# A change to a kernel

A Trainium2 kernel in raw Bass. Each change is traced through the code before it is run; then its result is given, and at the end why.

## The inputs

From the reference program:

~~~python
D_MODEL = 1024
BATCH = 1
SEQ = 512
DEPTH = 1
NSA_HEADS = 8
NSA_KV_GROUPS = 2
NSA_HPG = NSA_HEADS // NSA_KV_GROUPS
NSA_HEAD_DIM = 64
CMP_BLOCK = 32
CMP_STRIDE = 16
CMP_HIDDEN = 256
SLC_BLOCK = 64
SLC_COUNT = 16
WINDOW = 512
Q_BLOCK = 128
ROPE_THETA = 500000.0
ROPE_DIM = NSA_HEAD_DIM // 4
RET_HEADS = 4
RET_HEAD_DIM = 128
RET_CHUNK = 128
RET_ROT_BASE = 10000.0
MLP_HIDDEN = 4 * D_MODEL
NORM_EPS = 1e-6
NEG = -1e30
BIG = 1e30
NSA_Q_W = NSA_HEADS * NSA_HEAD_DIM
NSA_KV_W = NSA_KV_GROUPS * NSA_HEAD_DIM
RET_W = RET_HEADS * RET_HEAD_DIM
IN_SIZES = (NSA_Q_W, NSA_KV_W, NSA_KV_W, NSA_KV_W, NSA_KV_W, NSA_KV_W, NSA_KV_W, 3 * NSA_HEADS,
            RET_W, RET_W, RET_W, RET_W, D_MODEL, D_MODEL)
IN_WIDTH = sum(IN_SIZES)
DEPTH_2 = 2
N_A_LAYERS = DEPTH_2 // 2
N_B_LAYERS = DEPTH_2 - N_A_LAYERS
MLSTM_HEADS = 8
MLSTM_QK_DIM = D_MODEL // 2 // MLSTM_HEADS
MLSTM_V_DIM = D_MODEL // MLSTM_HEADS
MLSTM_CHUNK = 64
MLSTM_IN = sum(MLSTM_SPLITS)
D_FF = 2816
def setup_inputs(seed=0):
    out = dict(first_inputs(seed))
    for name, value in second_inputs(seed + 1).items():
        if name != "x":
            out[name + "_2"] = value
    return out
def setup_inputs(seed=0):
    import zlib
    import numpy as np
    out = dict(_drawn_inputs(seed))
    spreads = {}
    factors = {'cmp_pos_k': 8.0}
    for name, (base, spread) in spreads.items():
        noise = np.random.default_rng([zlib.crc32(name.encode()), seed]).standard_normal(out[name].shape)
        drawn = base * np.exp(spread * noise) if base else spread * noise
        out[name] = __import__('jax').numpy.asarray(drawn.astype(out[name].dtype))
    for name, factor in factors.items():
        out[name] = (out[name] * factor).astype(out[name].dtype)
    return out
~~~

## The kernel

This version passes the check below. Parts that the changes do not touch are left out, as marked.

~~~python
from contextlib import ExitStack
import numpy as np
import concourse.bass as bass
from concourse import mybir
F32, F32R = mybir.dt.float32, mybir.dt.float32r
BF16, I32 = mybir.dt.bfloat16, mybir.dt.int32
ACT = mybir.ActivationFunctionType
ALU = mybir.AluOpType
AX_X = mybir.AxisListType.X
P = 128
S = 512
D = 1024
KT = D // P
TT = S // P
SLOT = KT * 256
# ... lines 16 to 18 left out
HD, HQ, KV = 64, 8, 2
# ... lines 20 to 40 left out
        self.sem = sem
# ... lines 42 to 48 left out
    half, rot = 8, 16
# ... lines 50 to 67 left out
    at, off = {}, 0
    for k, v in c.items():
        at[k] = (off, off + v.shape[1])
# ... lines 71 to 88 left out
    f.update(mqk=(4, [(KT, 256)]), mg=(1, [(KT, 128)]), mv=(4, [(4, 512)]), mo=(4, [(4, 512)]), mout=(4, [(4, 512)]))
# ... lines 90 to 109 left out
        half = a.shape[0] // 2
# ... lines 111 to 148 left out
def build(nc, io, at):
    top = ExitStack()
    with top:
        def sb(ctx, name, shape, dt=F32):
            return ctx.enter_context(nc.sbuf_tensor(name, shape, dt))
        def tally(name):
            return Tally(top.enter_context(nc.semaphore(name)))
        raw = [sb(top, f"w_raw{r}", [P, SLOT]) for r in range(2)]
# ... lines 157 to 160 left out
            a_plain = sb(same, "a_plain", [P, KT, S])
        a_hi = sb(top, "a_hi", [P, KT, S], F32R)
# ... lines 163 to 201 left out
        bank = [top.enter_context(nc.psum_tensor(f"bank{i}", [P, 512], F32)) for i in range(8)]
        def cst(name):
            return const[:, at[name][0]:at[name][1]]
        ident = cst("ident")
        raw_loaded = [tally(f"raw_loaded{r}") for r in range(2)]
        hi_ready, lo_ready, hi_half_ready = (tally(n) for n in ("hi_ready", "lo_ready", "hi_half_ready"))
        first_half_in, second_half_in, lo_half_ready = tally("first_half_in"), tally("second_half_in"), tally("lo_half_ready")
# ... lines 209 to 219 left out
        gains_in, weights_in = tally("gains_in"), tally("weights_in")
        positions_in, den_ready = (tally(n) for n in ("positions_in", "den_ready"))
        scaled, updated, split_hi_done, split_lo_done = (tally(n) for n in ("scaled", "updated", "split_hi_done", "split_lo_done"))
        turned, turned_out, turned_hi = tally("turned"), tally("turned_out"), tally("turned_hi")
# ... lines 224 to 229 stand in the diff
        gap_ready, decay_ready, head_gated, weighted = (tally(n) for n in ("gap_ready", "decay_ready", "head_gated", "weighted"))
        act_step, dve_step, pe_step, pool_step = (tally(n) for n in ("act_step", "dve_step", "pe_step", "pool_step"))
        rows_stored = tally("rows_stored")
        key_bias_in = [tally(f"key_bias_in{n}") for n in range(3)]
        cmp_pe, cmp_dve, cmp_act, tables_dve, tables_act = (tally(n) for n in ("cmp_pe", "cmp_dve", "cmp_act", "tables_dve", "tables_act"))
        swapped, decays_in = [tally(f"swapped{n}") for n in range(5)], [tally(f"decays_in{r}") for r in range(2)]
        rotated, second_in = tally("rotated"), tally("second_in")
# ... lines 237 to 245 left out
        stream = {"slot": 0, "turn": 0}
        spare_w = [big_halves[3][:, n * SLOT:(n + 1) * SLOT] for n in range(2)]
        third_w = [a_lo[:, 4 * n:4 * n + 4, :].rearrange("p k s -> p (k s)") for n in range(2)]
        def ring_of(spec, nxt, b, slot, m):
# ... lines 250 to 253 left out
            turn = 1 if m["eager"] and not m["third"] and isinstance(b, int) and b > spec.blocks else 0
            return [x[(slot + m["turn"] + turn) % 2] for x in (w_hi, w_lo)]
        def load(eng, spec, b, slot, q):
            n = spec.forms[q][0] * spec.forms[q][1]
            src = spec.packed[b, :, 0:n] if isinstance(b, int) else spec.packed[bass.ds(b, 1), :, 0:n].rearrange("o p n -> (o p) n")
            eng.dma_start(raw[slot][:, 0:n], src).then_inc(raw_loaded[slot].sem, 16)
# ... lines 260 to 263 left out
        def loads(eng, spec, nxt, m):
            def one(b, q):
                eng.wait_ge(lo_ready.sem, m["lo"] + b - 1)
# ... lines 267 to 274 left out
            if nxt is not None:
                for b in range(min(2, nxt.blocks)):
                    e = spec.blocks + b
                    eng.wait_ge(lo_ready.sem, m["lo"] + e - 1)
# ... lines 279 to 281 left out
        def hi_part(act, spec, nxt, b, q, m, half=None):
# ... lines 283 to 289 left out
            if beyond:
                before += 16 * len(range(q, spec.blocks, 2))
                turn = 1
            else:
                turn = b // 2 + 1 if isinstance(b, int) else m["i"] + 2
            act.wait_ge(raw_loaded[slot].sem, before + 16 * turn)
# ... lines 296 to 302 left out
            act.activation(dst[0][:, cols], raw[slot][:, cols], ACT.Copy).then_inc(hi_half_ready.sem if half == 0 else hi_ready.sem, 1)
        def lo_part(dve, spec, nxt, b, q, m, half=None):
# ... lines 305 to 310 left out
            if half == 0:
                dve.wait_ge(hi_half_ready.sem, m["hi_half"] + 1)
            else:
                dve.wait_ge(hi_ready.sem, m["hi"] + b + 1)
            cols = columns_of(n, half)
            if (nxt if beyond else spec).stacked:
                w, src = (x[:, 0:n].rearrange("p (k c) -> p k c", c=P)[:, :, P // 2:P] for x in (dst[0], raw[slot]))
# ... lines 318 to 327 stand in the diff
                    "up": updated.n, "shi": split_hi_done.n, "slo": split_lo_done.n, "i": 0}
        def finish(spec):
            for b in range(spec.blocks):
                slot = (stream["slot"] + b) % 2
                raw_loaded[slot].n += 16
            stream["slot"] = (stream["slot"] + spec.blocks) % 2
            for t in (hi_ready, lo_ready, products_done):
                t.n += spec.blocks
        def none(eng, b, slot, m):
            pass
        def split_between(eng, spec, nxt, m, part, early, late, ahead, crossed=False):
# ... lines 339 to 355 left out
            for b in range(first, n):
                early(eng, b, slot(b % 2), m)
                if n > 1 and b + 2 <= n and not ((crossed or m["third_ahead"]) and b == 0):
                    part(eng, spec, nxt, b + 2, b % 2, m)
# ... lines 360 to 365 stand in the diff
            return pe.matmul(out, w[1], x[0], start=False, stop=last)
        def run(*stages):
            uses = {e for s in stages for e in s}
# ... lines 369 to 401 left out
        def dense(name, chunks, early_dve=none, late_dve=none, early_act=none, late_act=none, tile_ready=None,
                  ahead_dve=next_weights, ahead_act=next_weights, between=None, halves=None, halved=False):
# ... lines 404 to 406 left out
            between = between or {}
# ... lines 408 to 413 left out
            def tensor(pe):
                def begin(b, q):
                    if not (halved and b < 2):
                        pe.wait_ge(lo_ready.sem, m["lo"] + b + 1)
# ... lines 418 to 445 left out
                        pe.wait_ge(hi_ready.sem, m["hi"] + 1)
# ... lines 447 to 457 left out
                        pe.wait_ge(lo_ready.sem, m["lo"] + 1)
# ... lines 459 to 493 left out
                def by_chunk(b, q, first=False):
                    slot, ring, sets = begin(b, q)
                    n = 0
                    for c in range(len(sets)):
                        for k in range(len(sets[c])):
                            if first and (b, n) in between:
                                between[b, n](pe)
                            if first and halved and b == 1 and c == 0 and k in (0, len(sets[c]) // 2):
                                pe.wait_ge(*((lo_half_ready.sem, 2) if k == 0 else (lo_ready.sem, m["lo"] + 2)))
# ... lines 503 to 533 left out
                        by_chunk(i * 2, 0)
                        by_chunk(i * 2 + 1, 1)
            finish(spec)
            evacuated.n += spec.blocks
# ... lines 538 to 544 stand in the diff
            tiles, width = spec.forms[0]
            def rows(fn):
                def early(eng, b, slot, m):
                    if fn is None or slot == m["slot"]:
                        return
                    g = (b - 1) // 2 if isinstance(b, int) else m["i"]
                    for t in range(TT):
                        if t < TT - 1:
                            eng.wait_ge(rows_done.sem, m["rows"] + g * (TT - 1) + t + 1)
                        else:
                            eng.wait_ge(products_done.sem, m["prod"] + 2 * g + 2)
                        fn(eng, g, t).then_inc(rows_out.sem, 1)
# ... lines 557 to 559 left out
            def scalar(act):
                split_between(act, spec, nxt, m, hi_part, rows(evac_act), late_act, next_weights)
            def vector(dve):
                split_between(dve, spec, nxt, m, lo_part, rows(evac_dve), late_dve, next_weights)
# ... lines 564 to 575 stand in the diff
                            x = [a[:, t * P:(t + 1) * P] for a in xs[q * tiles + k]]
                            w = [ring[(slot + m["turn"]) % 2][:, k * width:(k + 1) * width] for ring in (w_hi, w_lo)]
                            last = three_products(pe, bank[4 + t][:, 0:width], x, w, q == 0 and k == 0,
                                                  q == 1 and k == tiles - 1)
# ... lines 580 to 591 left out
        a_tiles = [(a_hi[:, k, :], a_lo[:, k, :]) for k in range(KT)]
# ... lines 593 to 601 left out
        def add_square(dve, k, b_sq, b_sum, dst, tiles):
            dve.wait_ge(squared.sem, b_sq + k + 1)
            if k == 0:
                dve.tensor_copy(dst[:, :], tiles[0][:, :]).then_inc(summed.sem, 1)
            else:
                dve.wait_ge(summed.sem, b_sum + k)
                dve.tensor_tensor(dst[:, :], dst[:, :], tiles[k % 2][:, :], ALU.add).then_inc(summed.sem, 1)
        def column_sums(pe, col, src, first, last):
            for t in range(TT):
                ins = pe.matmul(bank[7][:, col + t:col + t + 1], src[:, t * P:(t + 1) * P], mean_of[:, 0:1],
                                start=first and t == 0, stop=last and t == TT - 1)
            return ins
        def spread(pe, dst, col):
            for t in range(TT):
                ins = pe.matmul(dst[:, t * P:(t + 1) * P], col[:, t:t + 1].broadcast_to([P, P]), ident, start=True, stop=True)
            return ins
        def high(act, k, vec, src=xT):
            act.activation(a_hi[:, k, :], src[:, k, :], ACT.Copy, scale=vec(k)).then_inc(split_hi_done.sem, 1)
# ... lines 620 to 674 left out
                dve.wait_ge(halves_done.sem if last else products_done.sem, m["half"] + KT // 4 if last else m["prod"] + b + 1)
# ... lines 676 to 718 left out
        def rows_post(name, y, post, xs, ready, low_bank, add, pre, ahead_act=next_weights, ahead_dve=next_weights,
                      with_tile=None, turn_x=False, keep=None):
# ... lines 721 to 746 left out
                    sp.wait_ge(lo_ready.sem, m["lo"] + b - 1)
                    load(sp, spec, b, (slot0 + b) % 2, 0)
                sp.wait_ge(lo_ready.sem, m["lo"] + 3)
# ... lines 750 to 752 left out
                    sp.wait_ge(lo_ready.sem, m["lo"] + 4)
# ... lines 754 to 790 left out
                    pe.wait_ge(lo_ready.sem, m["lo"] + b + 1)
# ... lines 792 to 807 left out
                        pe.wait_ge(lo_ready.sem, m["lo"] + q + 3)
# ... lines 809 to 894 left out
            def take(dve, g, t):
                if add:
                    y_done(dve, g, t)
                    part = rows_of(y, t, g)
                    dve.tensor_tensor(part, as_tiles((first_banks, second_banks)[g][t]), part, ALU.add).then_inc(y_taken.sem, 1)
# ... lines 900 to 1000 left out
        def first_tiles():
# ... lines 1002 to 1064 left out
            def ahead_dve(dve, second_block):
# ... lines 1066 to 1070 left out
                def low_half(b, half):
                    dve.wait_ge((hi_half_ready, hi_ready)[half].sem, (0, LEAD)[half] + b + 1)
                    cols = columns_of(SLOT, half)
                    dve.tensor_tensor(w_lo[b][:, cols], raw[b][:, cols], w_hi[b][:, cols].bitcast(F32),
                                      ALU.subtract).then_inc((lo_half_ready, lo_ready)[half].sem, 1)
# ... lines 1076 to 1109 left out
                pe_root(pe)
            squared.n += KT
            summed.n += KT
            split_hi_done.n += KT
# ... lines 1114 to 1119 stand in the diff
                                                          between={(1, 7): end_of_first, (1, 11): in_second}, halved=True)
        def scaled_to(dst, scale=1.0):
            def early(dve, b, slot, m):
                dve.wait_ge(products_done.sem, m["prod"] + b + 1)
                for c in range(2):
                    out, src = dst[:, bass.ds(b * 2 + c, 1), :], bank[2 * slot + c][:, None, :]
                    if scale == 1.0:
                        ins = dve.tensor_tensor(out, src, inv[:, None, :], ALU.mult)
                    else:
                        ins = dve.scalar_tensor_tensor(out, src, scale, inv[:, None, :], ALU.mult, ALU.mult)
                ins.then_inc(evacuated.sem, 1)
            return early
        def copy_to(dst):
            def early(dve, b, slot, m):
                dve.wait_ge(products_done.sem, m["prod"] + b + 1)
                for c in range(2):
                    ins = dve.tensor_copy(dst[:, bass.ds(b * 2 + c, 1), :], bank[home(b, slot, m) + c][:, None, :])
                ins.then_inc(evacuated.sem, 1)
            return early
        def add_to(dst):
            def early(dve, b, slot, m):
                dve.wait_ge(products_done.sem, m["prod"] + b + 1)
                for c in range(2):
                    y = dst[:, bass.ds(b * 2 + c, 1), :]
                    ins = dve.tensor_tensor(y, bank[2 * slot + c][:, None, :], y, ALU.add)
                ins.then_inc(evacuated.sem, 1)
            return early
        def scaled_by(dst, scale):
            def early(dve, b, slot, m):
                dve.wait_ge(products_done.sem, m["prod"] + b + 1)
                for c in range(2):
                    ins = dve.tensor_scalar(dst[:, bass.ds(b * 2 + c, 1), :], bank[2 * slot + c][:, None, :], scale, None, ALU.mult)
                ins.then_inc(evacuated.sem, 1)
# ... lines 1153 to 1157 left out
        def rope_tables(work, pos_i, freq, cos, sin):
            ang, turns, rest = work
            a0 = at["angles"][0]
            b_a, b_d = tables_act.n, tables_dve.n
            def dve_part(dve):
# ... lines 1163 to 1178 left out
                dve.wait_ge(tables_dve.sem, b_d + 1)
# ... lines 1180 to 1182 left out
            def act_part(act):
                act.wait_ge(tables_dve.sem, b_d + 1)
                act.activation(sin[:, :], rest[:, :], ACT.Sin).then_inc(tables_act.sem, 1)
                act.wait_ge(tables_dve.sem, b_d + 2)
                act.activation(cos[:, :], turns[:, :], ACT.Sin).then_inc(tables_act.sem, 1)
                act.wait_ge(tables_act.sem, b_a + 1)
                act.activation(sin[:, :], sin[:, :], ACT.Copy, scale=const[:, a0 + freq + 1:a0 + freq + 2]).then_inc(tables_act.sem, 1)
# ... lines 1190 to 1201 stand in the diff
            groups = G * pairs
# ... lines 1203 to 1213 stand in the diff
                return 2 * (TT * (u // G) + sum(len(x) for x in GROUPS[:u % G]))
            def score_bank(u, e):
                return bank[(2 if u % 2 and u >= EARLY else 6 if u % 2 else 0) + e]
            def column(x, u, r, e):
                return x[u % 3][:, 2 * r + e:2 * r + e + 1]
            def steps(first, end, step):
                for s in range(first, end):
                    step(s, lambda lead: s - lead if 0 <= s - lead < groups else None)
            def last_of(u):
                return u is not None and u % G == G - 1
            def score(pe, u):
# ... lines 1225 to 1235 left out
                if u >= 2:
                    pe.wait_ge(max_ready.sem, b_m + 2 * (u - 1))
                for i, w, at in members(u):
                    for e in range(2):
                        last = pe.matmul(out[e][:, at:at + w], q[heads[e], i * P:(i + 1) * P], k[heads[e], 0:w],
                                         start=at == 0, stop=not causal and (i, at) == GROUPS[u % G][-1])
                if causal:
                    for i, w, at in members(u):
                        for e in range(2):
# ... lines 1245 to 1265 stand in the diff
                        rows = slice(64 * e, 64 * e + 64)
                        last = pe.matmul(out[rows, j * P:S], vals[:, j, rows], turned_keys(p, e, j),
                                         start=j == 0 and not (together and p == 1),
                                         stop=j == TT - 1 and not (together and p == 0))
                last.then_inc(out_ready.sem, 1)
# ... lines 1271 to 1285 left out
            def maximum(dve, u):
                if bias_ready is not None and u % G == 0:
                    dve.wait_ge(*bias_ready(u // G))
                dve.wait_ge(scores_ready.sem, b_s + u + 1)
                if u >= 3:
                    dve.wait_ge(probs_turned.sem, b_t + 2 * u - 4)
                for e in range(2):
# ... lines 1293 to 1295 left out
                    last.then_inc(max_ready.sem, 1)
            def weigh(dve, u):
# ... lines 1298 to 1301 left out
                for r, (i, w, at) in enumerate(members(u)):
                    for e in range(2):
                        x, scale = prob(u, e)[:, at:at + w], column(row_sum, u, r, e)
                        if factor is None:
                            ins = dve.tensor_scalar(x, x, scale, None, ALU.mult)
                        else:
                            ins = dve.tensor_scalar(x, x, scale, factor(n, e, i), ALU.mult, ALU.mult)
                        ins.then_inc(weighted.sem, 1)
            def take(dve, u):
                n, p = u // G, u // G % 2
                if together and p == 0:
                    return
# ... lines 1314 to 1329 stand in the diff
                for e in range(2):
                    act.wait_ge(max_ready.sem, b_m + 2 * u + e + 1)
# ... lines 1332 to 1349 stand in the diff
                    copy(act, unit(LAG))
                if unit(0) is not None:
                    exponential(act, unit(0))
            def scalar(act):
                steps(EARLY, groups + LAG + 1, lambda s, unit: step_of_act(act, s, unit))
            def begin_act(act):
                act.activation(warm[:, :], one[:, :], ACT.Exp)
                steps(0, EARLY, lambda s, unit: step_of_act(act, s, unit))
# ... lines 1358 to 1365 stand in the diff
        def region(off, *shape):
            x = shared[:, off:off + int(np.prod(shape))]
            if len(shape) == 1:
# ... lines 1369 to 1371 left out
        def first_projections(o, vg, gate, tables, first_attention):
            qk, rqk = big_tiles(0), big_tiles(2)
# ... lines 1374 to 1379 left out
            probs_t = big[3][:, 3072:4096].rearrange("p (g s) -> p g s", g=KV)
            work = [big_tiles(3)[:, n, :] for n in range(3)]
            cos, sin = (big_tiles(3)[:, n, :] for n in (4, 5))
# ... lines 1383 to 1413 left out
            def rotate_one(dve, n):
# ... lines 1415 to 1417 left out
                rotate(dve, x, y, cos, sin).then_inc(rotated.sem, 1)
# ... lines 1419 to 1621 left out
        def nsa(o, vg, gate, ready, free):
            qk = big_tiles(0)
# ... lines 1624 to 1626 left out
            def finish(dve, n, out):
                dst = o[:, n // 2, :]
                return dve.tensor_tensor(dst, out[:, :], dst, ALU.add)
# ... lines 1630 to 1634 left out
        def retention(o, tables, sigs):
            qk = big_tiles(2)
            vg = big[3][:, 0:TT * 2 * RH * RD].rearrange("p (t g n) -> p t g n", t=TT, g=2)
            cat_hi, cat_lo = big_tiles(0, dt=F32R), big_tiles(1, dt=F32R)
            swapped_q, swapped_k = big_tiles(0, 4, 4), big_tiles(1, 4, 4)
# ... lines 1640 to 1645 left out
            def transfers(pool):
                pool.wait_ge(out_ready.sem, b_att)
# ... lines 1648 to 1654 left out
            def split_act(act):
                act.wait_ge(out_done.sem, b_done)
                for k in range(4):
                    act.activation(cat_hi[:, k, :], o[:, k, :], ACT.Copy).then_inc(split_hi_done.sem, 1)
# ... lines 1659 to 1661 left out
                    dve.tensor_tensor(cat_lo[:, k, :], o[:, k, :], cat_hi[:, k, :].bitcast(F32), ALU.subtract).then_inc(split_lo_done.sem, 1)
            rotated.n += 2
            split_hi_done.n += 4
# ... lines 1665 to 1676 stand in the diff
            b_s, b_w, b_o, b_od = scores_ready.n, weighted.n, out_ready.n, out_done.n
            b_hg, b_r, b_t, b_th, b_to, b_rows, b_a = head_gated.n, root_ready.n, turned.n, turned_hi.n, turned_out.n, rows_out.n, act_step.n
            score_order, score_at = (0, 1, 3, 2), {0: (4, 0), 1: (5, 0), 3: (5, 384), 2: (6, 0)}
            turn_bank = [bank[b] for b in (4, 5, 6, 4)]
# ... lines 1681 to 1683 left out
            def scores(pe, n, tiles):
                if n == 0:
                    pe.wait_ge(rotated.sem, b_rot + 2)
                    pe.wait_ge(rows_out.sem, b_rows)
                pe.wait_ge(weighted.sem, b_w + TT * n)
                for j in tiles:
                    pe.matmul(score_tile(j), qk[:, 4 + n, j * P:(j + 1) * P], qk[:, n, j * P:S], start=True, stop=True).then_inc(scores_ready.sem, 1)
            def values(pe, n):
                pe.wait_ge(weighted.sem, b_w + TT * (n + 1))
                pe.wait_ge(out_done.sem, b_od + n)
# ... lines 1694 to 1697 left out
                last.then_inc(out_ready.sem, 1)
            def turn(pe, n):
# ... lines 1700 to 1705 left out
            def weigh(dve, n, first, last):
                dve.wait_ge(decays_in[n % 2].sem, 16 * (n // 2 + 1))
                if n >= 2:
                    dve.wait_ge(out_ready.sem, b_o + n - 1)
# ... lines 1710 to 1719 left out
            def gate(dve, n):
                dve.wait_ge(out_done.sem, b_od + n + 1)
# ... lines 1722 to 1726 left out
            def low_turned(dve, n):
                dve.wait_ge(turned_hi.sem, b_th + n + 1)
                dve.tensor_tensor(cat_lo[:, 4 + n, :], turn_bank[n][:, :], cat_hi[:, 4 + n, :].bitcast(F32), ALU.subtract).then_inc(turned_out.sem, 1)
            def take(act, n):
                act.wait_ge(out_ready.sem, b_o + n + 1)
                act.activation(h[n][:, :, :], bank[7][:, :].rearrange("p (t d) -> p t d", d=RD), ACT.Copy)
                for i in range(TT):
                    last = act.activation(total[:, i * P:(i + 1) * P], bank[7][:, i * P:(i + 1) * P], ACT.Square, accum_out=ssq[:, n, i:i + 1])
                last.then_inc(out_done.sem, 1)
            def roots(act, r):
                x = slice(2 * r, 2 * r + 2)
                act.wait_ge(out_done.sem, b_od + 2 * r + 2)
# ... lines 1739 to 1884 left out
        def mlp(rows, spare, h_hi, h_lo, b_sum, ready):
# ... lines 1886 to 1930 left out
                first = {"vector": lambda dve: dve.tensor_tensor(final_pre[:, :], gains[:, 2 * KT:3 * KT], gains[:, 3 * KT:4 * KT], ALU.mult)}
# ... lines 1932 to 1987 left out
        def mlstm(ctx, b_sum, ready, rows, spare):
# ... lines 1989 to 2015 left out
            def v_rows(dve, g, t):
# ... lines 2017 to 2020 left out
            stages.append(dense("mqk", two_chunks(a_tiles), scaled_to(qk), x_update, tile_ready=ready, ahead_act=root_act,
                                ahead_dve=root_dve, between={(0, "end"): mean_pe, (1, 4): root_pe}))
            b_a, b_d, b_p, b_st = act_step.n, dve_step.n, pe_step.n, rows_stored.n
            sig_begin, sig_log, sig_end = log_sigmoid(lf[:, :], t1[:, :], t2[:, :], b_a, b_d)
            def gate_bias(dve, b, slot, m):
# ... lines 2026 to 2033 left out
            def gate_sums(dve, b, slot, m):
# ... lines 2035 to 2047 left out
            def gate_exps(act, b, slot, m):
                if b == 0:
                    sig_log(act)
                elif b == 1:
                    act.wait_ge(dve_step.sem, b_d + 2)
# ... lines 2053 to 2060 stand in the diff
                pe.wait_ge(evacuated.sem, b_e)
                for t in range(TT):
                    pe.transpose(bank[0][:, t * MH:(t + 1) * MH], ig[:, t * P:(t + 1) * P], ident[0:MH, 0:MH])
                pe.wait_ge(act_step.sem, b_a + 2)
# ... lines 2065 to 2079 left out
            b_s, b_w, b_o, b_od, b_n = scores_ready.n, weighted.n, out_ready.n, out_done.n, den_ready.n
            b_g, b_x, b_hg, b_r = gap_ready.n, decay_ready.n, head_gated.n, root_ready.n
            b_t, b_th, b_to = turned.n, turned_hi.n, turned_out.n
# ... lines 2083 to 2090 left out
            def turn_bank(n):
                return bank[7 if n % 2 == 0 else 4]
# ... lines 2093 to 2095 left out
            def rows_move(pool):
                pool.wait_ge(dve_step.sem, b_d + 2)
# ... lines 2098 to 2114 left out
            def values(pe, n):
                pe.wait_ge(weighted.sem, b_w + PER * (n // 2) + PER - 1 + n % 2)
                pe.wait_ge(out_done.sem, b_od + n)
# ... lines 2118 to 2121 left out
                last.then_inc(out_ready.sem, 1)
# ... lines 2123 to 2125 left out
                pe.wait_ge(lo_ready.sem, m["lo"] + b + 1)
# ... lines 2127 to 2301 left out
            def take(act, n):
                act.wait_ge(den_ready.sem, b_n + n + 1)
                for b in range(2):
                    act.activation(h[n][:, 2 * b:2 * b + 2, :], outs[b][:, :, 0:MV], ACT.Copy)
                for i in range(TT):
                    last = act.activation(total[:, i * MV:(i + 1) * MV], outs[i // 2][:, i % 2, 0:MV], ACT.Square, accum_out=ssq[:, n, i:i + 1])
                last.then_inc(out_done.sem, 1)
# ... lines 2309 to 2424 left out
                            dve.wait_ge(halves_done.sem, m["half"] + ((b + 1) // 2 if isinstance(b, int) else m["i"] + 1))
# ... lines 2426 to 2465 left out
        def fox(y, begin, small):
                gT = y
                with ExitStack() as inner:
                    kT, qT = big_tiles(1), big_tiles(2)
                    v = big[3][:, 0:TT * FH * FD].rearrange("p (t n) -> p t n", t=TT)
                    with ExitStack() as tmp:
# ... lines 2472 to 2486 left out
                        b_a, b_d = act_step.n, dve_step.n
                        sig_begin, sig_log, sig_end = log_sigmoid(lf[:, :], t1[:, :], t2[:, :], b_a, b_d)
                        def gate_bias(dve, b, slot, m):
# ... lines 2490 to 2495 left out
                        def gate_sums(dve, b, slot, m):
# ... lines 2497 to 2501 left out
                        def gate_logs(act, b, slot, m):
# ... lines 2503 to 2516 left out
                        def first_bias_rows(pool):
                            pool.wait_ge(dve_step.sem, b_d + 2)
                            pool.dma_start(io["row_scratch"][:, :], t1[:, :]).then_inc(rows_stored.sem, 16)
                            pool.wait_ge(rows_stored.sem, b_row + 16)
                            bias_rows(pool, 0)
                            bias_rows(pool, 1)
# ... lines 2523 to 2530 stand in the diff
                            for c in range(2):
                                ins = act.activation(gT[:, b * 2 + c, :], bank[2 * slot + c][:, :], ACT.Sigmoid)
                            ins.then_inc(evacuated.sem, 1)
# ... lines 2534 to 2536 left out
                def finish(dve, n, out):
                    return dve.tensor_tensor(gT[:, n, :], out[:, :], gT[:, n, :], ALU.mult)
# ... lines 2539 to 2542 left out
                def next_bias_rows(pool):
                    for n in range(2, FH // 2):
                        if n == 2:
                            pool.wait_ge(evacuated.sem, b_evac + 4)
                        if n >= 3:
                            pool.wait_ge(max_ready.sem, b_max + 2 * 3 * (n - 1))
                        bias_rows(pool, n)
                for n in range(FH // 2):
                    key_bias_in[bias_loaded(n)[0]].n += 32
                b_hi, b_lo, b_done = split_hi_done.n, split_lo_done.n, out_done.n
                def split_high(act):
                    for k in range(KT):
                        act.wait_ge(out_done.sem, b_done + k + 1)
                        act.activation(a_hi[:, k, :], gT[:, k, :], ACT.Copy).then_inc(split_hi_done.sem, 1)
                def split_low(dve, tiles):
                    for k in tiles:
                        dve.wait_ge(split_hi_done.sem, b_hi + k + 1)
                        dve.tensor_tensor(a_lo[:, k, :], gT[:, k, :], a_hi[:, k, :].bitcast(F32), ALU.subtract).then_inc(split_lo_done.sem, 1)
                def prob(u, e):
                    if u == 2:
                        return fx_probs_t[2][:, e, :]
                    return (sq + y_part + [a_plain[:, r, :] for r in (4, 5)])[2 * (u % 3) + e]
                attend, begin_act, begin_dve, ahead_pe = attention(
                    FH // 4, lambda n: qT[:, n, :], lambda n: kT[:, n, :], lambda n: v[:, :, n * P:(n + 1) * P], (evacuated.sem, evacuated.n + 3), None, finish, False,
                    fx_probs_t, prob, (evacuated.n + 4, rows_out.n, cmp_dve.n),
                    lambda n, e, i: bias_tile(n)[:, e, 0:(i + 1) * P], bias_ready, True, lambda dve: split_low(dve, range(KT - 1)))
                def begin_high(act):
                    act.wait_ge(rows_stored.sem, b_row + 16)
                    begin_act(act)
                def begins(begin):
                    return lambda eng, b, slot, m: begin(eng) if b == 2 else None
                stage = dense(
                    "fq", two_chunks(a_tiles), scaled_by(qT, float(FD) ** -0.5), begins(begin_dve), none, begins(begin_high),
                    between={(3, 3): ahead_pe(0), (3, 5): ahead_pe(1), (3, 10): ahead_pe(2), (3, 13): ahead_pe(3)})
# ... lines 2577 to 2581 left out
                return stages + more, begin, lambda pool: pool.wait_ge(out_ready.sem, b_out)
        y = big_tiles(0)
        o, vg, gate = region(0, 4, S), region(5120, TT, 280), region(6240, TT, GATES)
        tables = [region(6336 + S * n, S) for n in range(2)]
        sigs = [work4[:, 0:2, :], work4[:, 2:4, :], region(5120, 2, S), region(5120 + 2 * S, 2, S)]
        stages = first_projections(o, vg, gate, tables, lambda *args: nsa(o, vg, gate, *args))
# ... lines 2588 to 2614 left out
    packed, at, decay = shape_constants()
# ... lines 2616 to 2637 left out
~~~

## The check

Each version is built for the chip and then run in the instruction-level simulator with its race detector on. The run must end, and the outputs must be finite and agree with the reference within bounds. A version can fail by a data race, a semaphore race, a deadlock, NaN or inf, wrong values, a read of memory that it has not written, or a refusal by the build. The simulator fills memory that was never written with NaN and refuses most reads of bytes that still belong to an earlier tile.

## Change 1, to the kernel above

~~~diff
--- before.py
+++ after.py
@@ -224,6 +224,7 @@
         keys_staged = tally("keys_staged")
         scores_ready, max_ready, probs_ready = (tally(n) for n in ("scores_ready", "max_ready", "probs_ready"))
         probs_turned, probs_copied, out_ready, out_done = (tally(n) for n in ("probs_turned", "probs_copied", "out_ready", "out_done"))
+        last_copied = tally("last_copied")
         bias_row_in = [tally(f"bias_row_in{r}") for r in range(2)]
         bias_row_used = tally("bias_row_used")
         logits_ready = tally("logits_ready")
@@ -318,10 +319,9 @@
                 dve.tensor_tensor(w, src, w.bitcast(F32), ALU.subtract).then_inc(lo_ready.sem, 1)
                 return
             ins = dve.tensor_tensor(dst[1][:, cols], raw[slot][:, cols], dst[0][:, cols].bitcast(F32), ALU.subtract)
-            if half != 0:
-                ins.then_inc(lo_ready.sem, 1)
+            ins.then_inc(lo_half_ready.sem if half == 0 else lo_ready.sem, 1)
         def marks():
-            return {"slot": stream["slot"], "turn": stream["turn"], "eager": False, "third": False, "crossed": False, "third_ahead": False, "shift": 0, "raw": [t.n for t in raw_loaded], "hi": hi_ready.n, "lo": lo_ready.n, "hi_half": hi_half_ready.n,
+            return {"slot": stream["slot"], "turn": stream["turn"], "eager": False, "third": False, "crossed": False, "third_ahead": False, "shift": 0, "raw": [t.n for t in raw_loaded], "hi": hi_ready.n, "lo": lo_ready.n, "hi_half": hi_half_ready.n, "lo_half": lo_half_ready.n,
                     "prod": products_done.n, "evac": evacuated.n, "rows": rows_done.n, "rowsout": rows_out.n,
                     "part": part_ready.n, "pused": part_used.n, "gelu": gelu_ready.n, "tap": tapped.n, "hid": hid_ready.n, "first": first_out.n,
                     "sq": squared.n, "sum": summed.n, "mixed": mixed.n, "half": halves_done.n, "hout": half_out.n,
@@ -360,6 +360,9 @@
                 late(eng, b, slot(b % 2), m)
         def next_weights(eng, second_block):
             second_block()
+        def next_halves(eng, second_block):
+            for half in range(2):
+                second_block(half)
         def three_products(pe, out, w, x, first, last):
             pe.matmul(out, w[0], x[0], start=first, stop=False)
             pe.matmul(out, w[0], x[1], start=False, stop=False)
@@ -538,7 +541,7 @@
             if len(chunks[-1]) > 1:
                 halves_done.n += spec.blocks // 2
             return {"sync": sync, "scalar": scalar, "vector": vector, "tensor": tensor}
-        def dense_rows(name, evac_dve=None, evac_act=None, late_dve=none, late_act=none, between=None, xs=None, tile_ready=None):
+        def dense_rows(name, evac_dve=None, evac_act=None, late_dve=none, late_act=none, between=None, xs=None, tile_ready=None, halved=False):
             spec, nxt, m = specs[name], after(name), marks()
             between = between or {}
             xs = xs or a_tiles
@@ -564,12 +567,17 @@
             def tensor(pe):
                 def use(b, q):
                     slot = (m["slot"] + q) % 2
-                    pe.wait_ge(lo_ready.sem, m["lo"] + b + 1)
+                    if halved and b == 0:
+                        pe.wait_ge(lo_half_ready.sem, m["lo_half"])
+                    else:
+                        pe.wait_ge(lo_ready.sem, m["lo"] + b + 1)
                     g = b // 2
                     for t in range(TT):
                         if q == 0:
                             pe.wait_ge(rows_out.sem, m["rowsout"] + g * TT + (t + 1 - TT))
                         for k in range(tiles):
+                            if halved and (b, t, k) == (0, 0, tiles // 2):
+                                pe.wait_ge(lo_ready.sem, m["lo"] + 1)
                             if tile_ready is not None and b < 2 and t == 0:
                                 for ready in tile_ready(q * tiles + k):
                                     pe.wait_ge(*ready)
@@ -1114,6 +1122,7 @@
             split_lo_done.n += KT
             pool_step.n += 3
             hi_half_ready.n += 2
+            lo_half_ready.n += 2
             for t in (inputs_in[1], inputs_in[3], gains_in):
                 t.n += 16
             return {"sync": sync, "gpsimd": gpsimd, "tensor": warm_up}, constants, dict(ahead_act=ahead_act, ahead_dve=ahead_dve, tile_ready=halves_ready(b_hi, b_lo),
@@ -1190,12 +1199,16 @@
             tables_act.n += 3
             tables_dve.n += 2
             return dve_part, act_part
-        def rotate(dve, x, swapped_x, cos, sin):
+        def rotated_parts(dve, x, swapped_x, cos, sin):
             like = list(x.shape)
             dve.tensor_tensor(x, x, cos[:, None, :].broadcast_to(like), ALU.mult)
             dve.tensor_tensor(swapped_x, swapped_x, sin[:, None, :].broadcast_to(like), ALU.mult)
+        def rotated_sum(dve, x, swapped_x):
             dve.drain()
             return dve.tensor_tensor(x, x, swapped_x, ALU.add)
+        def rotate(dve, x, swapped_x, cos, sin):
+            rotated_parts(dve, x, swapped_x, cos, sin)
+            return rotated_sum(dve, x, swapped_x)
         def attention(turns_n, q_of, k_of, v_of, ready, factor, finish, together, lent, prob, free, bias_of, bias_ready=None, causal=False, ends=None):
             GROUPS = (((0, 0), (1, P)), ((2, 0),), ((3, 0),))
             G, LAG, EARLY, pairs = len(GROUPS), 3, 4, 2 * turns_n
@@ -1203,11 +1216,14 @@
             probs_t = [lent[0:2], lent[2:4]]
             def turned_keys(p, e, j):
                 return probs_t[p][e][:, j, j * P:S] if j < 3 else probs_t[p][e][:, 1, 0:P]
-            turn_bank, out_bank = bank[4:6], (bank[7], bank[6])
+            out_bank = (bank[7], bank[6])
             b_s, b_m, b_p = scores_ready.n, max_ready.n, probs_ready.n
             b_n, b_t, b_c, b_o, b_d = weighted.n, probs_turned.n, probs_copied.n, out_ready.n, out_done.n
             b_e, b_ro, b_cd = free
+            b_l = last_copied.n
             heads = [slice(64 * e, 64 * e + 64) for e in range(2)]
+            def output(n):
+                return out_bank[(n // 2 + 1) % 2 if together else n % 2]
             def members(u):
                 return [(i, (i + 1) * P, at) for i, at in GROUPS[u % G]]
             def parts_until(u):
@@ -1245,21 +1261,29 @@
                             last = pe.matmul(out[e][:, at + i * P:at + w], ident_b[:, :], bias_b[:, :], start=False,
                                              stop=(i, at) == GROUPS[u % G][-1])
                 last.then_inc(scores_ready.sem, 1)
+            def turn_bank(u, e):
+                return score_bank(u, e) if u == groups - 2 else bank[4 + e]
             def turn(pe, u):
                 pe.wait_ge(weighted.sem, b_n + parts_until(u + 1))
                 for e in range(2):
-                    if u >= 1:
+                    if u == groups - 1:
+                        pe.wait_ge(probs_copied.sem, b_c + 2 * (u - 2) + e + 1)
+                    elif u >= 1 and u != groups - 2:
                         pe.wait_ge(probs_copied.sem, b_c + 2 * u + e - 1)
                     for i, w, at in members(u):
                         for j in range(at, at + w, P):
-                            last = pe.transpose(turn_bank[e][:, j:j + P], prob(u, e)[:, j:j + P], ident)
+                            last = pe.transpose(turn_bank(u, e)[:, j:j + P], prob(u, e)[:, j:j + P], ident)
                     last.then_inc(probs_turned.sem, 1)
             def values(pe, u):
                 n, p = u // G, u // G % 2
-                pe.wait_ge(probs_copied.sem, b_c + 2 * u + 2)
-                if n >= 2:
-                    pe.wait_ge(out_done.sem, b_d + (n // 2 if together else n - 1))
-                out = out_bank[0 if together else p]
+                if u == groups - 1:
+                    pe.wait_ge(probs_copied.sem, b_c + 2 * u)
+                    pe.wait_ge(last_copied.sem, b_l + 2)
+                else:
+                    pe.wait_ge(probs_copied.sem, b_c + 2 * u + 2)
+                if n >= (4 if together else 2):
+                    pe.wait_ge(out_done.sem, b_d + (n // 2 if together else n) - 1)
+                out = output(n)
                 vals = v_of(n)
                 for j in range(TT):
                     for e in range(2):
@@ -1314,16 +1338,18 @@
                 if ends is not None and n == pairs - 1:
                     ends(dve)
                 dve.wait_ge(out_ready.sem, b_o + n + 1)
-                finish(dve, n, out_bank[0 if together else p]).then_inc(out_done.sem, 1)
+                finish(dve, n, output(n)).then_inc(out_done.sem, 1)
             def step_of_dve(dve, s, unit):
                 if unit(0) is not None:
                     maximum(dve, unit(0))
                 if unit(1) is not None:
                     weigh(dve, unit(1))
-                if last_of(unit(LAG + 2)):
-                    take(dve, unit(LAG + 2))
+                if unit(LAG) is not None and unit(LAG) >= groups - 2:
+                    copy_second(dve, unit(LAG))
+                if last_of(unit(LAG + 3)):
+                    take(dve, unit(LAG + 3))
             def vector(dve):
-                steps(EARLY, groups + LAG + 3, lambda s, unit: step_of_dve(dve, s, unit))
+                steps(EARLY, groups + LAG + 4, lambda s, unit: step_of_dve(dve, s, unit))
             def begin_dve(dve):
                 steps(0, EARLY, lambda s, unit: step_of_dve(dve, s, unit))
             def exponential(act, u):
@@ -1332,18 +1358,28 @@
                     for r, (i, w, at) in enumerate(members(u)):
                         act.activation(prob(u, e)[:, at:at + w], prob(u, e)[:, at:at + w], ACT.Exp, scale=-1.0,
                                        bias=column(neg_max, u, r, e), accum_out=column(row_sum, u, r, e)).then_inc(probs_ready.sem, 1)
+            def copy_second(dve, u):
+                p = u // G % 2
+                dve.wait_ge(out_ready.sem, b_o + u // G - 1)
+                dve.wait_ge(probs_turned.sem, b_t + 2 * u + 2)
+                for i, w, at in members(u):
+                    if i == 3:
+                        dve.tensor_copy(turned_keys(p, 1, 3), turn_bank(u, 1)[:, 3 * P:4 * P])
+                    last = dve.tensor_copy(probs_t[p][1][:, 0:3, i * P:(i + 1) * P],
+                                           turn_bank(u, 1)[:, at:at + 3 * P].rearrange("p (j t) -> p j t", t=P))
+                last.then_inc(last_copied.sem, 1)
             def copy(act, u):
                 n, p = u // G, u // G % 2
                 if n >= 2:
                     act.wait_ge(out_ready.sem, b_o + n - 1)
-                for e in range(2):
+                for e in range(1 if u >= groups - 2 else 2):
                     act.wait_ge(probs_turned.sem, b_t + 2 * u + e + 1)
                     for i, w, at in members(u):
                         if i == 3:
-                            act.activation(turned_keys(p, e, 3), turn_bank[e][:, 3 * P:4 * P], ACT.Copy)
+                            act.activation(turned_keys(p, e, 3), turn_bank(u, e)[:, 3 * P:4 * P], ACT.Copy)
                         m = min(i + 1, 3)
                         last = act.activation(probs_t[p][e][:, 0:m, i * P:(i + 1) * P],
-                                              turn_bank[e][:, at:at + m * P].rearrange("p (j t) -> p j t", t=P), ACT.Copy)
+                                              turn_bank(u, e)[:, at:at + m * P].rearrange("p (j t) -> p j t", t=P), ACT.Copy)
                     last.then_inc(probs_copied.sem, 1)
             def step_of_act(act, s, unit):
                 if unit(LAG) is not None:
@@ -1358,8 +1394,10 @@
             scores_ready.n += groups
             for t in (probs_ready, weighted):
                 t.n += 2 * TT * pairs
-            for t in (max_ready, probs_turned, probs_copied):
+            for t in (max_ready, probs_turned):
                 t.n += 2 * groups
+            probs_copied.n += 2 * groups - 2
+            last_copied.n += 2
             out_ready.n += pairs
             out_done.n += turns_n if together else pairs
             return {"tensor": tensor, "vector": vector, "scalar": scalar}, begin_act, begin_dve, ahead_pe
@@ -1665,12 +1703,17 @@
             split_lo_done.n += 4
             stages = [{"gpsimd": transfers, "scalar": split_act, "vector": split_dve}]
             def rows_dve(dve, g, t):
+                if (g, t) == (0, TT - 1):
+                    rotated_sum(dve, qk[:, 0:4, :], swapped_q).then_inc(rotated.sem, 1)
                 return dve.tensor_scalar(vg[:, t, bass.ds(g, 1), :], bank[4 + t][:, None, :], inv_col[:, t:t + 1], None, ALU.mult)
             def rvg_late(dve, b, slot, m):
                 if b < 2:
                     dve.wait_ge(tables_act.sem, b_table)
                     dve.wait_ge(swapped[3 + b].sem, 32)
-                    rotate(dve, qk[:, 4 * b:4 * b + 4, :], (swapped_q, swapped_k)[b], *tables).then_inc(rotated.sem, 1)
+                    if b == 0:
+                        rotated_parts(dve, qk[:, 0:4, :], swapped_q, *tables)
+                    else:
+                        rotate(dve, qk[:, 4:8, :], swapped_k, *tables).then_inc(rotated.sem, 1)
             stages.append(dense_rows("rvg", evac_dve=rows_dve, late_dve=rvg_late,
                                      between={(0, 2): lambda pe: pe.wait_ge(out_done.sem, b_done)}))
             ssq, root = ret_ssq, ret_root
@@ -2053,8 +2096,10 @@
                     act.activation(t1[:, :], t1[:, :], ACT.Exp, scale=-1.0).then_inc(act_step.sem, 1)
             act_step.n += 2
             dve_step.n += 2
-            stages.append(dense("mg", [[[(k * P, a_tiles[k]) for k in range(KT)]]], gate_rows, gate_bias))
-            stages.append(dense_rows("mv", evac_dve=v_rows, late_dve=gate_sums, late_act=gate_exps))
+            stages.append(dense("mg", [[[(k * P, a_tiles[k]) for k in range(KT)]]], gate_rows, gate_bias, ahead_act=next_halves, ahead_dve=next_halves))
+            hi_half_ready.n += 1
+            lo_half_ready.n += 1
+            stages.append(dense_rows("mv", evac_dve=v_rows, late_dve=gate_sums, late_act=gate_exps, halved=True))
             b_e = evacuated.n
             def turn_tensor(pe):
                 pe.wait_ge(dve_step.sem, b_d + 2)
@@ -2523,8 +2568,10 @@
                         rows_stored.n += 16
                         act_step.n += 1
                         dve_step.n += 2
-                        stages.append(dense("ff", [[[(k * P, a_tiles[k]) for k in range(KT)]]], f_rows, gate_bias))
-                        stages.append(dense_rows("fv", evac_dve=v_rows, late_dve=gate_sums, late_act=gate_logs))
+                        stages.append(dense("ff", [[[(k * P, a_tiles[k]) for k in range(KT)]]], f_rows, gate_bias, ahead_act=next_halves, ahead_dve=next_halves))
+                        hi_half_ready.n += 1
+                        lo_half_ready.n += 1
+                        stages.append(dense_rows("fv", evac_dve=v_rows, late_dve=gate_sums, late_act=gate_logs, halved=True))
                         stages.append({"gpsimd": first_bias_rows})
                         def gates_act(act, b, slot, m):
                             act.wait_ge(products_done.sem, m["prod"] + b + 1)
~~~

### Trace

1. Hunks in order.
- New tally `last_copied`.
- `lo_part` with half 0 now increments `lo_half_ready`; `marks` records `lo_half`.
- `next_halves` calls `second_block(0)` and `second_block(1)`.
- `dense_rows` gains `halved`: block 0 waits on `lo_half_ready`, then on `lo_ready` at k = tiles//2.
- `first_tiles` adds `lo_half_ready.n += 2`.
- `rotate` is split into `rotated_parts` and `rotated_sum`.
- `attention`: `output(n)` picks bank 6 or 7; `turn_bank(u, e)` uses score banks for unit groups-2; waits change in `turn` and `values`; `take` moves to LAG+3; DVE `copy_second` is new; `copy` does only e=0 for the last two units; the tallies change.
- Retention: the q sum moves into `rows_dve`.
- `mg`/`mv` and `ff`/`fv` use halves.

2. Attention turn banks. G=3 and LAG=3; groups = 6·turns_n is even. For turns_n=2, groups=12. Unit 10 has members (2, 384, 0), unit 11 has (3, 512, 0). `score_bank(10, e)` is bank 0+e; unit 11 scores sit in banks 2+e. Can the transposes of unit 10 overwrite scores still being read? `turn` waits `weighted` to `parts_until(11)`; weighing follows the exponential, which waits on `max_ready` of unit 10. Units 12 and up do not exist, so banks 0 and 1 get no later score. Closed.

3. Turn waits. Unit 9 uses banks 4 and 5 and copies both halves on ACT: `probs_copied` reaches 19, then 20. `turn(11)` waits 2·9+e+1 = 19 for e=0, 20 for e=1, exactly the copies out of the banks it overwrites. A middle unit 5 waits 2·5+e-1 = 9, 10, the copies of unit 4. Unit 0 waits for none, as before.

4. Copy counts. ACT gives 20 through unit 9, one for unit 10 (21), one for unit 11 (22). `values(11)` waits 2·11 = 22 and `last_copied` at +2, which DVE reaches after units 10 and 11. Tallies: `2 * groups - 2` = 22 and 2. Within `attention`, each of these semaphores has one incrementing engine. Values at unit 8 wait 2·8+2 = 18, the full copies of units 0 to 8. These agree.

5. `copy_second` writes `probs_t[p][1]`, while ACT writes `probs_t[p][0]`. Is the destination still read by the pair two back? For u=10, u//G=3, the wait is `out_ready` at +2: pairs 0 and 1 are done, pair 1 being the last user of p=1. Shapes: i=2 copies 3 tiles from at=0; i=3 copies 3 tiles plus key 3, as `m = min(i+1, 3)` did. The source is fp32 PSUM, one input, legal for DVE. ACT reads bank 0 or 4, DVE bank 1 or 5; the Trainium skill's PSUM page makes a collision a matter of the same bank and quadrant. DVE waits 2u+2, the e=1 transpose of u, so PE has left that bank; PE's next writes there follow the waits of step 3 or of `values`.

6. Output banks. With `together`, pairs 0 and 1 go to `out_bank[1]` = bank 6, pairs 2 and 3 to bank 7. Early scores of units 1 and 3 also use banks 6 and 7. Could values of pair 0 hit bank 6 before `maximum(3)` has read it? `values(2)` waits `probs_copied` 6; ACT copies unit 2 at step 5, after `exponential(3)` at step 3, which waited on both `max_ready` counts of unit 3. Ordered. Pair 2 needs no `out_done`, since bank 7 has held no output. The accumulation of pair 1 continues in pair 0's bank because `n // 2` agrees. Without `together` bank and count equal the old ones: n-1 takes.

7. Does the later take make a cycle? Without `together`, `values` for pair n waits on take(n-2), DVE step 3n+2. That step needs scores 3n+2 and turns up to 3n-1, which PE issues before values of unit 3n+2. The last take is at step groups-1+6 = groups+5; the loop ends after groups+6. DVE step groups+1 runs `copy_second(groups-2)`; its turn needs weighing of that unit, DVE step groups-1. The `out_done` needed by the last pair is take(pairs-3), also at step groups-1. `ends` in fox waits for highs that need seven takes, all earlier than the eighth. No cycle.

8. After attention, can the next stage overwrite banks 0, 1, 4 or 5 before copying ends? PE has passed `values(groups-1)`, which waited for all copies. Banks 6 and 7 in `rvg` are t=2 and t=3; the between at (0, 2) waits `out_done` to `b_done`, covering the last take from bank 7.

9. Rotation. DVE order: late(0) runs `rotated_parts` on q; early(1) reaches (0, 3) and runs `rotated_sum` with its drain; late(1) rotates k. `rotated` still gets two increments before the wait for `b_rot + 2`. Between parts and sum DVE writes `vg` in big[3]; q is in big 2, `swapped_q` in big 0. The sum does not read the tables, and the drain separates it from the products.

10. Halves. `mv` is 4 tiles of 512; half 0 is k=0, 1, half 1 is k=2, 3. PE waits `lo_half_ready` to `m["lo_half"]`, recorded after the += 1, then at (0, 0, 2) `lo_ready` +1. Later t values come after it. The low half waits `hi_half_ready` +1 with mg's mark, taken before the tally rises; the low half so implies the high half.

11. Which block does `second_block` mean for a one-block stage? Those lines are left out. If it is the following block, DVE queue order still puts block 0's lows first and PE only waits longer. The signature taking a half is also left out; `half=None` in both parts suits it.

12. Could an older caller of `lo_part` with half 0 now raise `lo_half_ready` untallied, letting PE through early? `first_tiles` accounts for its two increments with += 2, and its literal wait for 2 precedes any later one. Any other caller lies in lines left out; no printed line shows one, so the verdict does not rest on it.

13. Weighing. No fault follows from the printed lines. The riskiest new access is unit groups-2's transposes in banks 0 and 1 with DVE reading one half; `probs_turned` at 2u+2 and the `last_copied` wait in `values` close it. What remains is the unseen tally of half-block callers. The forecast is a pass.

Verdict before the run: it passes the check (chance of passing: 79 in 100).

### Result

The version failed with a data race.

~~~text
RaceCondition: Single-core race (core 0)
WRITE(a_hi) without proper synchronization with prior op READ(a_plain) which is PE instruction #7469, but this WRITE is only synchronized with PE instructions through #7468.
Prior Instruction I-14133 :  PE Matmult wait:S[probs_copied]>=122 out=[dt.float32@bank5_set:[[512, 128], [1, 128]]] in=[dt.float32@const_sb_set:[[776, 128], [1, 128]], dt.float32@a_plain_set+2560:[[4096, 128], [1, 128]]] start_tensor_calc=True stop_tensor_calc=True is_transpose=True tile_size=(128, 128) tile_position=(0, 0) 
Current Instruction I-2452 : ACT Activation wait:S[out_done]>=54 out=[dt.float32r@a_hi_set+2560:[[4096, 128], [1, 512]]] in=[dt.float32@big0_set+2560:[[4096, 128], [1, 512]], 0, 1, 0] func=ActivationFunctionType.Copy  update:S[split_hi_done]++1
  Fi
~~~

## Trying a fix

The message pairs the ACT write of `a_hi` tile 5 (offset 2560 = 5 * 512) in `split_high`, waiting for `out_done` 54, with a PE transpose reading `a_plain` tile 5 into bank 5, whose own wait is `probs_copied` 122. The two tensors likely share bytes; the message is cut after "Fi". In fox, `prob(u, 1)` is that tile when u % 3 is 2, except at u == 2. Eight pairs give 24 units, so it is read last by `turn(pe, 23)`, e=1. Wait 54 covers only pair 5. Formerly ACT reached `split_high` after `copy` had waited for both turns of unit 23. `for e in range(1 if u >= groups - 2 else 2)` drops the second wait, leaving PE covered through e=0: #7468, not #7469. ACT must again wait for 2 * groups turns. Placed in `copy`, the wait protects every later ACT write, in every attention.

~~~diff
--- before.py
+++ after.py
@@ -1382,4 +1382,6 @@
                                               turn_bank(u, e)[:, at:at + m * P].rearrange("p (j t) -> p j t", t=P), ACT.Copy)
                     last.then_inc(probs_copied.sem, 1)
+                if u == groups - 1:
+                    act.wait_ge(probs_turned.sem, b_t + 2 * groups)
             def step_of_act(act, s, unit):
                 if unit(LAG) is not None:
~~~

Every `a_hi` write of `split_high` now follows all 48 turn increments, including the read of `a_plain` tile 5. The wait stands after the last `probs_copied` increment, and the e=1 turn of unit 23 needs only copies of unit 21, so no cycle arises. No tally changes. `split_low` follows through `split_hi_done`. The remaining risk is another left-out use of the shared tiles, or a fault in a stage the stopped run had not reached. Chance of passing: 86 in 100.

The patched version passed the check.

The run confirms that 48 turns before `split_high` end the reported race; it was not a run on a chip. The patch cures it, with more order than needed: writes k=0 to 4 and the other attentions also wait, so ACT gives up running past the e=1 turn. The shared bytes were a guess at left-out lines, as were the eight pairs and the tile that `prob` picks; the message's tensor names, offsets and instruction numbers fit them. "needs only copies of unit 21" is false: that turn also waits for `weighted`. There is still no cycle, because ACT issues the exponentials that the weighing needs before the added wait.

## Why change 1 failed

The deciding rule, from the Trainium skill's architecture page, is that separate engines are ordered only by semaphores; the message reports that ACT's write was ordered only behind PE instruction #7468, not behind the read in #7469. Before the change, the wait in ACT's own e=1 copy of the last unit stood ahead of `split_high` in ACT's program order and protected its writes. A chip has the same missing order and could overwrite probabilities still being read; ACT's intervening activations may hide it. Not run.

The trace in hindsight. No step visited the buffers that the transposes feeding the moved copies read. Step 8 asked only "can the next stage overwrite banks 0, 1, 4 or 5 before copying ends?", as if banks were all that the removed ACT wait protected. Steps 3 and 4 counted with 12 units and did not open fox's `prob`.

Step 7 came closest: it noted that `ends` "waits for highs that need seven takes", but used this only to exclude a cycle. The printed `prob` names `a_plain[:, r, :] for r in (4, 5)`, `split_high` writes `a_hi[:, k, :]`, and `a_plain` stands in a separate context `same`, which hints at shared storage. The take of pair 5 falls at DVE step 23, while `copy_second` of unit 23, the new wait for its e=1 turn, falls at step 26. That is the gap. k=4 is covered by ACT's remaining e=0 copy; k=6 and 7 by takes issued after that `copy_second`. Step 13 is false where it says that "What remains is the unseen tally of half-block callers": the writes of `split_high` remained too, and its forecast of a pass did not weigh them. The patched version closes the gap on ACT itself. The counts of steps 3 and 4 hold.

To carry over. When a copy moves from one engine to another, list every later access that relied on the copy's wait, by the old engine or by an engine that waits for it, including writes over the producer's input buffers under an aliased name. Check for each caller that another wait still orders each of them.
